# A change to a kernel

A Trainium2 kernel in Tile for eight cores. Each change is traced through the code before it is run; then its result is given, and at the end why.

## The inputs

From the reference program:

~~~python
D_MODEL = 2048
BATCH = 1
SEQ = 256
DEPTH = 2
N_MIXERS = 2
N_CONV_LAYERS = (DEPTH + 1) // 2
N_SB_LAYERS = DEPTH // 2
N_HEADS = 16
HEAD_DIM = D_MODEL // N_HEADS
CONV_WIDTH = 31
FFN_CONV_WIDTH = 3
D_FF = 5632
BLOCK_Q = 128
RMS_EPS = 1e-6
LN_EPS = 1e-5
kernel_name = "hybrid_conformer_stickbreaking_convffn_adaln"
_drawn_inputs = setup_float32
def setup_float32(seed: int = 0) -> dict:
    key = jax.random.key(0)
    ks = jax.random.split(key, 24)
    D, F = D_MODEL, D_FF
    nrm = jax.random.normal
    f32 = jnp.float32
    return {
        'x': nrm(ks[0], (BATCH, SEQ, D), f32),
        'c': nrm(ks[1], (BATCH, D), f32),
        'mix_norm_g': 1.0 + 0.01 * nrm(ks[2], (DEPTH, D), f32),
        'mix_mod_w': nrm(ks[3], (DEPTH, D, 3 * D), f32) * (0.5 * D ** -0.5),
        'mix_mod_b': 0.01 * nrm(ks[4], (DEPTH, 3 * D), f32),
        'cv_pw1_w': nrm(ks[5], (N_CONV_LAYERS, D, 2 * D), f32) * D ** -0.5,
        'cv_pw1_b': 0.01 * nrm(ks[6], (N_CONV_LAYERS, 2 * D), f32),
        'cv_dw_w': nrm(ks[7], (N_CONV_LAYERS, CONV_WIDTH, D), f32) * CONV_WIDTH ** -0.5,
        'cv_dw_b': 0.01 * nrm(ks[8], (N_CONV_LAYERS, D), f32),
        'cv_ln_g': 1.0 + 0.01 * nrm(ks[9], (N_CONV_LAYERS, D), f32),
        'cv_ln_b': 0.01 * nrm(ks[10], (N_CONV_LAYERS, D), f32),
        'cv_pw2_w': nrm(ks[11], (N_CONV_LAYERS, D, D), f32) * D ** -0.5,
        'cv_pw2_b': 0.01 * nrm(ks[12], (N_CONV_LAYERS, D), f32),
        'sb_qkv_w': nrm(ks[13], (N_SB_LAYERS, D, 3 * D), f32) * D ** -0.5,
        'sb_o_w': nrm(ks[14], (N_SB_LAYERS, D, D), f32) * D ** -0.5,
        'ffn_norm_g': 1.0 + 0.01 * nrm(ks[15], (DEPTH, D), f32),
        'ffn_mod_w': nrm(ks[16], (DEPTH, D, 3 * D), f32) * (0.5 * D ** -0.5),
        'ffn_mod_b': 0.01 * nrm(ks[17], (DEPTH, 3 * D), f32),
        'ffn_up_w': nrm(ks[18], (DEPTH, D, 2 * F), f32) * D ** -0.5,
        'ffn_dw_w': nrm(ks[19], (DEPTH, FFN_CONV_WIDTH, 2 * F), f32) * FFN_CONV_WIDTH ** -0.5,
        'ffn_dw_b': 0.01 * nrm(ks[20], (DEPTH, 2 * F), f32),
        'ffn_down_w': nrm(ks[21], (DEPTH, F, D), f32) * F ** -0.5,
        'final_norm_g': 1.0 + 0.01 * nrm(ks[22], (D,), f32),
    }
def setup_float32(seed=0):
    import zlib
    import numpy as np
    out = dict(_drawn_inputs(seed))
    spreads = {}
    factors = {'mix_norm_g': 8.0,
     'mix_mod_b': 5.209,
     'cv_pw1_b': 8.0,
     'cv_dw_b': 8.0,
     'cv_ln_g': 8.0,
     'cv_ln_b': 21.606,
     'cv_pw2_b': 8.0,
     'ffn_norm_g': 8.0,
     'ffn_mod_b': 5.09,
     'ffn_dw_b': 8.0,
     'final_norm_g': 32.481}
    for name, (base, spread) in spreads.items():
        noise = np.random.default_rng([zlib.crc32(name.encode()), seed]).standard_normal(out[name].shape)
        drawn = base * np.exp(spread * noise) if base else spread * noise
        out[name] = __import__('jax').numpy.asarray(drawn.astype(out[name].dtype))
    for name, factor in factors.items():
        out[name] = (out[name] * factor).astype(out[name].dtype)
    return out
def setup_inputs():
    return {k: jnp.asarray(v).astype(jnp.bfloat16) for k, v in setup_float32(0).items()}
~~~

## The kernel

This version passes the check below. Parts that the changes do not touch are left out, as marked.

~~~python
import math
import ml_dtypes
import numpy as np
from concourse import bass, mybir
BF = mybir.dt.bfloat16
F32 = mybir.dt.float32
AF = mybir.ActivationFunctionType
OP = mybir.AluOpType
AX = mybir.AxisListType
ALL = [list(range(8))]
D = 2048
RMS_EPS = 1e-6
LN_EPS = 1e-5
SCALE = 1.0 / math.sqrt(128.0)
ZW = 262
W1 = 32
WINDOW = 900_000
def input_shard_spec():
    m = ("core_a", "core_b", "hbm")
    return {
        "x": (None, None, m),
        "mix_norm_g": (None, m),
# ... lines 23 to 33 left out
def kernel(tc, ins, outs):
    nc = tc.nc
    out = outs[0]
    eng = mybir.EngineType
    with (
        tc.sbuf_pool(name="const", bufs=1) as cp,
        tc.sbuf_pool(name="wts", bufs=1) as wp,
        tc.sbuf_pool(name="acts", bufs=1) as ap,
        tc.sbuf_pool(name="tmp", bufs=3) as tp,
        tc.psum_pool(name="ps", bufs=1) as pp,
        tc.manual_schedule(engines={eng.PE, eng.DVE, eng.Activation, eng.Pool, eng.SP}),
    ):
        Kernel(tc, nc, ins, out, cp, wp, ap, tp, pp).run()
class Kernel:
    def __init__(self, tc, nc, ins, out, cp, wp, ap, tp, pp):
        self.tc, self.nc, self.ins, self.out = tc, nc, ins, out
        self.cp, self.wp, self.ap, self.tp, self.pp = cp, wp, ap, tp, pp
        self.mid = None
        self.hold = 0
        self.wd, self.wbytes, self.wlast = [], 0, None
    def mm(self):
        return self.pp.tile([128, 512], F32, name="mm", tag="mm", bufs=4)
    def cv(self):
        return self.pp.tile([128, 512], F32, name="cv", tag="cv", bufs=2)
    def ms(self):
        return self.pp.tile([128, 512], F32, name="ms", tag="ms", bufs=2)
    def junk(self, n):
        p = self.cv()
        for _ in range(n):
            self.nc.tensor.matmul(p[:, 0:128], self.eyeb, self.eyeb, start=True, stop=True)
    def wdma(self, dst, src):
        ins = self.nc.sync.dma_start(out=dst, in_=src).ins
# ... lines 66 to 71 left out
        if self.wlast is not None:
            self.tc.add_manual_dep(
# ... lines 74 to 77 left out
            )
        self.wd.append((ins, self.wbytes))
    def load_k(self, t, w, step=4, between=None):
        w = w.rearrange("(k p) c -> p k c", p=128)
        for k in range(0, 16, step):
            self.wdma(t[:, k : k + step, :], w[:, k : k + step, :])
            if between:
                between()
    def load_cols(self, w, col=None, between=None):
        t = self.wp.tile([128, 16, 256], BF, name="w8", tag="w8", bufs=7)
        self.load_k(t, w if col is None else w[:, bass.ds(col, 256)], between=between)
        return t
    def run(self):
        nc, ins = self.nc, self.ins
        self.setup()
        evs = []
        evs = [self.ap.tile([128, 8, ZW // 2], F32, name=f"evz{h}") for h in range(2)]
        self.evz = [evs, evs]
        self.evv = [self.ap.tile([128, 8, 256], BF, name=f"evv{h}") for h in range(2)]
        self.evr = self.evv
        self.evs = [self.ap.tile([128, 8, 3], F32, name=f"evs{h}") for h in range(2)]
        self.evf = [self.ap.tile([128, 8, 1], F32, name=f"evf{h}") for h in range(3)]
        self.evd = self.ap.tile([128, 8, 2], F32, name="evd")
        shared = [t[:] for t in (*evs, *self.evv, *self.evs, *self.evf, self.evd)]
        with self.tc.collective(replica_groups=ALL, shared_outs=shared, sems=28) as cc:
            self.cc = cc
            self.nsem = 0
            self.warm = self.ap.tile([128, 2], F32, name="warm")
            nc.vector.memset(self.warm[:], 0.0)
            self.gather(self.evd, self.warm[:])
            self.body()
    def gather(self, dst, src, a2a=False, cols=None):
        dst = dst if cols is None else dst[:, :, 0:cols]
        s = self.cc.sems[self.nsem]
        self.nsem += 1
        if a2a:
            inc = self.cc.remote_dma_broadcast_einops(dst[:], src, remote_sem=s, rearrange="R p S f -> S p R f")
        else:
            inc = self.cc.remote_dma_broadcast_einops(dst[:], src, remote_sem=s, repeat="R p f -> S p R f")
        self.cc.wait_inc(s, inc, acquire=[dst[:]])
    def setup(self):
        nc, ins, cp = self.nc, self.ins, self.cp
        nc.scalar.preload_act_table_set("silu_and_others")
        S1 = cp.tile([16, 128], BF, name="S1")
        nc.sync.dma_start(out=S1[:], in_=ins["c"][0].rearrange("(k p) -> k p", p=128))
        self.pid = nc.sync.partition_id()
        gpid = nc.gpsimd.partition_id()
        eye = np.eye(128, dtype=np.float32)
        tri = np.tril(np.ones((128, 128), np.float32))
        neg = np.where(np.arange(128)[:, None] < np.arange(128)[None, :], 0.0, -1e30).astype(np.float32)
        cst = nc.inline_tensor(np.concatenate([eye, tri, neg], axis=1).astype(ml_dtypes.bfloat16), name="cst")
        cstb = cp.tile([128, 3, 128], BF, name="cst_sb")
        a = nc.scalar
        a.dma_start(out=cstb[:], in_=cst[:].rearrange("p (a b) -> p a b", a=3))
        self.x_in = cp.tile([128, 2, 256], BF, name="x_in")
        a.dma_start(out=self.x_in[:], in_=ins["x"][0].rearrange("(h p) c -> p h c", p=128))
        G1 = cp.tile([10, 256], BF, name="G1")
        G2 = cp.tile([31, 256], BF, name="G2")
        G3 = cp.tile([13, 256], BF, name="G3")
        S3 = self.ap.tile([8, 2, 704], BF, name="S3", tag="rsend", bufs=2)
        g = nc.gpsimd
        mb = lambda n, p: ins[n].rearrange("l (j c) -> l j c", c=2048)[:, :, bass.ds(p * 256, 256)]
        a.dma_start(out=G2[:, :], in_=ins["cv_dw_w"][0])
        a.dma_start(out=G1[8:10, :], in_=ins["mix_norm_g"][:, :])
        g.dma_start(out=G1[0:6, :], in_=mb("mix_mod_b", gpid))
        g.dma_start(out=G1[6:8, :], in_=ins["cv_pw1_b"][0].rearrange("(j c) -> j c", c=2048)[:, bass.ds(gpid * 256, 256)])
        gv = lambda n: ins[n].rearrange("r (g c) -> r g c", g=2)[:, :, bass.ds(gpid * 704, 704)]
        g.dma_start(
            out=S3[0:6, :, :],
            in_=ins["ffn_dw_w"].rearrange("l k (g c) -> (l k) g c", g=2)[:, :, bass.ds(gpid * 704, 704)],
        )
        g.dma_start(out=S3[6:8, :, :], in_=gv("ffn_dw_b"))
        self.comb = cp.tile([8, 2, 64], BF, name="comb")
        g.tensor_copy(self.comb[:], S3[:, :, 256:320])
        self.mod_w = {}
        self.load_mod(0, (1, 0))
        w = ins["cv_pw1_w"][0]
        self.pw1 = [self.load_cols(w, self.pid * 256)]
        q = nc.sync
        small = [(G3[0:6, :], mb("ffn_mod_b", self.pid)), (G3[6:8, :], ins["ffn_norm_g"][:, :])]
        small += [(G3[8:9, :], ins["final_norm_g"][:].rearrange("(a c) -> a c", a=1))]
        small += [(G3[9 + i : 10 + i, :], ins[n][:, :]) for i, n in enumerate(("cv_dw_b", "cv_ln_g", "cv_ln_b", "cv_pw2_b"))]
        def one():
            if small:
                dst, src = small.pop(0)
                q.dma_start(out=dst, in_=src)
        self.pw1.append(self.load_cols(w, self.pid * 256 + 2048, between=one))
        self.load_mod(0, (2,), between=one)
        self.load_mod(1, (1, 0))
        self.pw2 = self.load_cols(ins["cv_pw2_w"][0])
        self.eyeb, self.neg = cstb[:, 0, :], cstb[:, 2, :]
        self.sc = cp.tile([128, 16], BF, name="sc")
        p = self.pp.tile([128, 128], BF, name="trp", tag="ms", bufs=2)
        nc.tensor.transpose(p[:, 0:16], S1[:], self.eyeb[0:16, 0:16])
        nc.scalar.activation(self.sc[:], p[:, 0:16], AF.Silu)
        f = cp.tile([128, 2, 128], F32, name="cst_f")
        nc.vector.tensor_copy(f[:], cstb[:, 0:2, :])
        self.eye, self.tri = f[:, 0, :], f[:, 1, :]
        self.oneb = cp.tile([128, 1], BF, name="oneb")
        nc.vector.memset(self.oneb[:], 1.0)
        self.ones = cp.tile([128, 128], F32, name="ones")
        nc.vector.memset(self.ones[:], 1.0)
        self.dn = [self.wp.tile([128, 6, 1024], BF, name=f"dn{q}") for q in range(2)]
        self.act = self.ap.tile([128, 6, 256], BF, name="act")
        for t in (*self.dn, self.act):
            nc.gpsimd.memset(t[64:128, 5, :], 0.0)
        self.xs = cp.tile([128, 2, 256], F32, name="xs")
        for h in range(2):
            p = self.pp.tile([128, 256], BF, name="trp", tag="ms", bufs=2)
            for t in range(2):
                nc.tensor.transpose(p[:, t * 128 : t * 128 + 128], self.x_in[:, h, t * 128 : t * 128 + 128], self.eyeb)
            nc.vector.tensor_copy(self.xs[:, :, h * 128 : h * 128 + 128], p[:].rearrange("p (t f) -> p t f", t=2))
        self.V1 = cp.tile([128, 2, 10], F32, name="V1")
        self.V2 = cp.tile([128, 2, 31], F32, name="V2")
        self.V = cp.tile([128, 2, 13], F32, name="V")
        self.V3 = cp.tile([128, 11, 8], F32, name="V3")
        self.rows(G2, 31, self.V2, 0.5)
        self.dg31 = cp.tile([128, 62, 128], BF, name="dg31", tag="big")
        self.make_dg31(0, 33, (0, 0, 1))
        self.rows(G1, 10, self.V1, 1.0)
        self.S3, self.G3 = S3, G3
        self.wsum = cp.tile([128, 2, 11], F32, name="wsum")
    def rows(self, G, n, V, scale):
        p = self.pp.tile([128, 2, 64], BF, name="trp", tag="ms", bufs=2)
        for t in range(2):
            self.nc.tensor.transpose(p[:, t, 0:n], G[:, t * 128 : t * 128 + 128], self.eyeb[0:n, 0:n])
        self.nc.vector.tensor_scalar(out=V[:], in0=p[:, :, 0:n], scalar1=scale, scalar2=None, op0=OP.mult)
    def diag(self, out, col, e):
        if e == 0:
            self.nc.vector.tensor_scalar(out=out, in0=self.eyeb, scalar1=col, scalar2=None, op0=OP.mult)
        elif e == 1:
            self.nc.scalar.activation(out, self.eyeb, AF.Copy, scale=col)
        else:
            self.nc.gpsimd.tensor_scalar(out=out, in0=self.eyeb, scalar1=col, scalar2=None, op0=OP.mult)
    def make_dg31(self, lo, hi, engines):
        for n, i in enumerate(range(lo, hi)):
            self.diag(self.dg31[:, i, :], self.V2[:, i // 31, i % 31 : i % 31 + 1], engines[n % len(engines)])
    def load_v3(self):
        nc = self.nc
        S3 = self.S3
        comb = self.comb
        p = self.pp.tile([128, 11, 8], BF, name="trp", tag="ms", bufs=2)
        for m in range(11):
            pair, gv = divmod(m, 2)
            c = pair * 128 if pair < 2 else 320 + (pair - 2) * 128
            src = comb[:].rearrange("r g c -> r (g c)") if m == 10 else S3[:, gv, c : c + 128]
            nc.tensor.transpose(p[:, m, :], src, self.eyeb[0:8, 0:8])
        nc.vector.tensor_copy(self.V3[:], p[:])
        for l in range(2):
            nc.vector.tensor_reduce(
                out=self.wsum[:, l, :], in_=self.V3[:, :, l * 3 : l * 3 + 3], axis=AX.X, op=OP.add
            )
    def dg3_jobs(self, l, dg):
        return dg, [
            lambda i=i, m=m, k=k: self.diag(
                dg[:, i, k, :], self.V3[:, m, l * 3 + k : l * 3 + k + 1], 1 if k == 1 else 0
            )
            for i, m in ((0, 0), (1, 2), (5, 10), (2, 4), (3, 6), (4, 8))
            for k in range(3)
        ]
    def load_mod(self, s, parts, between=None):
        w = self.ins["mix_mod_w" if s % 2 == 0 else "ffn_mod_w"][s // 2]
        for j in parts:
            self.mod_w[s, j] = self.load_cols(w, self.pid * 256 + 2048 * j, between)
    def mod(self, s, parts):
        nc = self.nc
        p = self.ms()
        for j in parts:
            w = self.mod_w.pop((s, j))
            for t in range(2):
                c = (j * 2 + t) * W1
                for k in range(16):
                    nc.tensor.matmul(
                        p[:, c : c + W1],
                        w[:, k, t * 128 : t * 128 + 128],
                        self.sc[:, k : k + 1].to_broadcast([128, W1]),
                        start=k == 0,
                        stop=k == 15,
                    )
        V, b0 = (self.V1, 3 * (s // 2)) if s % 2 == 0 else (self.V, 3 * (s // 2))
        lo, hi = min(parts), max(parts) + 1
        m = self.cp.tile([128, 6], F32, name=f"mod{s}_{lo}")
        nc.vector.tensor_tensor(
            out=m[:, lo * 2 : hi * 2].rearrange("p (j t) -> p j t", t=2),
            in0=p[:, lo * 2 * W1 : hi * 2 * W1].rearrange("p (j t w) -> p j t w", t=2, w=W1)[:, :, :, 0],
            in1=V[:, :, b0 + lo : b0 + hi].rearrange("p t j -> p j t"),
            op=OP.add,
        )
        return m
    def mod_A(self, s, m):
        g = self.V1[:, :, 8 + s // 2] if s % 2 == 0 else self.V[:, :, 6 + s // 2]
        A = self.cp.tile([128, 2], F32, name=f"A{s}")
        self.nc.vector.scalar_tensor_tensor(
            out=A[:], in0=m[:, 2:4], scalar=1.0, in1=g, op0=OP.add, op1=OP.mult
        )
        return A
    def z_sq(self, h, dve=False):
        xs = self.xs[:, :, h * 128 : h * 128 + 128]
        sq = self.tp.tile([128, 2, 128], BF, name="sq")
        if dve:
            self.nc.vector.tensor_tensor(out=sq[:], in0=xs, in1=xs, op=OP.mult)
            return sq
        for t in range(2):
            self.nc.scalar.activation(sq[:, t, :], xs[:, t, :], AF.Square)
        return sq
    def z_ss(self, sq, p=None):
        p = self.ms() if p is None else p
        for t in range(2):
            self.nc.tensor.matmul(p[:, 0:1], sq[:, t, :], self.oneb[:], start=t == 0, stop=t == 1)
        return p
    def send_z(self, s, h, m, A, p=None, dve=False):
        nc = self.nc
        payf = self.ap.tile([128, ZW // 2], F32, name="pay", tag="pay", bufs=2)
        pay = payf[:].bitcast(BF)
        xs = self.xs[:, :, h * 128 : h * 128 + 128]
        pv = pay[:, 0:260].rearrange("p (t f) -> p t f", t=2)
        sq = self.z_sq(h, dve) if p is None else None
        for t in range(2):
            nc.vector.tensor_scalar(
                out=pv[:, t, 0:128], in0=xs[:, t, :], scalar1=A[:, t : t + 1], scalar2=None, op0=OP.mult
            )
        nc.gpsimd.tensor_copy(pv[:, :, 128:130], m[:, 0:2].unsqueeze(2).to_broadcast([128, 2, 2]))
        def rest():
            self.put_ss(payf, self.z_ss(sq) if p is None else p)
            self.gather(self.evz[s % 2][h], payf[:])
        return rest
    def put_ss(self, payf, p):
        self.nc.vector.tensor_scalar(
            out=payf[:, 130:131], in0=p[:, 0:1], scalar1=1.0 / D, scalar2=RMS_EPS / 8, op0=OP.mult, op1=OP.add
        )
    def do_mid(self):
        if self.hold:
            self.hold -= 1
            return
        f, self.mid = self.mid, None
        if f:
            f()
    def rsqrt(self, x, side=None):
        v = self.nc.vector
        y = self.tp.tile([128, 3], F32, name="rsy")
        t = self.tp.tile([128, 3], F32, name="rst")
        xh = self.tp.tile([128, 1], F32, name="rsx")
# ... lines 320 to 324 left out
        v.tensor_scalar(
            out=y[:, 0:1].bitcast(I32), in0=t[:, 0:1].bitcast(I32), scalar1=-1, scalar2=0x5F3759DF, op0=OP.mult, op1=OP.add
        )
        for i in range(2):
# ... lines 329 to 332 left out
            v.scalar_tensor_tensor(out=y[:, i + 1 : i + 2], in0=ti, scalar=1.5, in1=yi, op0=OP.subtract, op1=OP.mult)
        return y[:, 2:3]
    def rsqrt_ln(self, x):
        y = self.tp.tile([128, 2], F32, name="rsl")
        self.nc.scalar.activation(y[:, 0:1], x[:], AF.Ln)
        self.nc.scalar.activation(y[:, 1:2], y[:, 0:1], AF.Exp, scale=-0.5)
        return y[:, 1:2]
    def rstd_a(self, s, h, ln=False):
        ss = self.tp.tile([128, 1], F32, name="ss")
        self.nc.vector.tensor_reduce(out=ss[:], in_=self.evz[s % 2][h][:, :, 130], axis=AX.X, op=OP.add)
        return self.rsqrt_ln(ss) if ln else self.rsqrt(ss)
    def rstd_b(self, y):
        nc = self.nc
        p = self.ms()
        nc.tensor.matmul(p[:, 0:128], y.to_broadcast([128, 128]), self.eye, start=True, stop=True)
        r = self.ap.tile([128, 128], F32, name="rbc", tag="rbc", bufs=3)
        nc.scalar.copy(r[:], p[:, 0:128])
        return r
    def proj(self, s, h, lhs):
        p = self.mm()
        n = 129 if h == 0 else 128
        ev = self.evz[s % 2][h][:].bitcast(BF)
        for k in range(16):
            r, t = divmod(k, 2)
            self.nc.tensor.matmul(p[:, 0:n], lhs(k), ev[:, r, t * 130 : t * 130 + n], start=k == 0, stop=k == 15)
        return p
    def body(self):
        pss = [self.z_ss(self.z_sq(h), self.cv()) for h in range(2)]
        m0 = self.mod(0, (1, 0))
        A0 = self.mod_A(0, m0)
        for h in range(2):
            self.send_z(0, h, m0, A0, pss[h])()
        self.junk(30)
        self.make_dg31(33, 62, (0, 0, 1))
        self.conformer()
        self.ffn(0)
        self.attention()
        self.ffn(1)
    def load_pw1(self):
        w = self.ins["cv_pw1_w"][0]
        self.pw1 = [self.load_cols(w, self.pid * 256 + 2048 * j) for j in range(2)]
    def conformer(self):
        nc = self.nc
        self.load_up(0)
        self.load_down(0)
        self.load_mod(1, (2,))
        self.load_mod(2, (1, 0, 2))
        w = self.ins["sb_qkv_w"][0]
        self.qkv = [self.load_cols(w, self.pid * 256 + 2048 * j) for j in range(3)]
        self.load_mod(3, (1, 0))
        self.ow = self.load_cols(self.ins["sb_o_w"][0])
        gp = self.ap.tile([128, 2, 286], BF, name="gp")
        nc.vector.memset(gp[:, :, 0:30], 0.0)
        self.bias1 = self.cp.tile([128, 4], F32, name="bias_pw1")
        self.hb1 = self.cp.tile([128, 2], F32, name="hb_pw1")
        self.cvb = self.ap.tile([128, 2, 2, 128], F32, name="cvb", tag="cvq")
        tile = lambda h, j, t: self.proj(0, h, lambda k: self.pw1[j][:, k, t * 128 : t * 128 + 128])
        y = self.rstd_a(0, 0)
        pv = [tile(0, 0, 0), tile(0, 0, 1)]
        r0 = self.rstd_b(y)
        v0 = [self.glu_val(0, t, pv[t], r0) for t in range(2)]
        y = self.rstd_a(0, 1)
        pv = [tile(1, 0, 0), tile(1, 0, 1)]
        r1 = self.rstd_b(y)
        v1 = [self.glu_val(1, t, pv[t], r1) for t in range(2)]
        for t in range(2):
            self.glu_gate(0, t, tile(0, 1, t), r0, v0[t], gp)
        self.load_v3()
        self.rows(self.G3, 13, self.V, 1.0)
        self.dg0, dg0 = self.dg3_jobs(0, self.cp.tile([128, 6, 3, 128], BF, name="dg3_0"))
        for j in dg0:
            j()
        for t in range(2):
            self.conv_tile(0, t, gp)
        p = tile(1, 1, 0)
        self.conv_stats(0)
        self.glu_gate(1, 0, p, r1, v1[0], gp)
        self.glu_gate(1, 1, tile(1, 1, 1), r1, v1[1], gp)
        mg = self.mod(0, (2,))
        lns = {}
        def ln(h):
            lns[h] = self.ln_a(h)
        self.conv_tile(1, 0, gp, lambda: ln(0))
        self.ln_b(0, *lns[0])
        msc = self.mod(1, (1,))
        A1 = self.mod_A(1, msc)
        m1 = self.mod(1, (0,))
        gb = self.tp.tile([128, 2], F32, name="gb")
        nc.vector.tensor_tensor(out=gb[:], in0=mg[:, 4:6], in1=self.V[:, :, 12], op=OP.mult)
        self.conv_tile(1, 1, gp)
        for t in range(2):
            nc.vector.tensor_scalar(
                out=self.xs[:, t, :], in0=self.xs[:, t, :], scalar1=gb[:, t : t + 1], scalar2=None, op0=OP.add
            )
        self.junk(6)
        self.colproj(self.pw2, 0, mg, lambda: self.conv_stats(1))
        rest = self.send_z(1, 0, m1, A1)
        self.junk(10)
        rest()
        ln(1)
        self.junk(14)
        self.ln_b(1, *lns[1])
        self.junk(10)
        def second():
            self.colproj(self.pw2, 1, mg)
            self.mid = self.send_z(1, 1, m1, A1, dve=True)
        self.second = [(6, second)]
    def glu_val(self, h, t, pv, r):
        nc = self.nc
        bv = self.bias1[:, t : t + 1]
        if h == 0:
            nc.vector.tensor_tensor(out=bv, in0=pv[:, 128:129], in1=self.V1[:, t, 6:7], op=OP.add)
        vt = self.tp.tile([128, 128], F32, name="vt", bufs=4)
        nc.vector.tensor_tensor(out=vt[:], in0=pv[:, 0:128], in1=r[:], op=OP.mult)
        nc.scalar.activation(vt[:], vt[:], AF.Identity, bias=bv)
        return vt
    def glu_gate(self, h, t, pg, r, vt, gp):
        nc = self.nc
        bg = self.hb1[:, t : t + 1]
        if h == 0:
            nc.vector.tensor_scalar(
                out=bg, in0=pg[:, 128:129], scalar1=self.V1[:, t, 7:8], scalar2=0.5, op0=OP.add, op1=OP.mult
            )
        gt = self.tp.tile([128, 128], F32, name="gt", bufs=2)
        nc.vector.tensor_tensor(out=gt[:], in0=pg[:, 0:128], in1=r[:], op=OP.mult)
        nc.scalar.activation(gt[:], gt[:], AF.Tanh, bias=bg, scale=0.5)
        nc.vector.scalar_tensor_tensor(
            out=gp[:, t, 30 + h * 128 : 158 + h * 128], in0=gt[:], scalar=1.0, in1=vt[:], op0=OP.add, op1=OP.mult
        )
    def conv_tile(self, h, t, gp, mid=None):
        nc = self.nc
        p = self.cv()
        for k in range(31):
            nc.tensor.matmul(
                p[:, 0:128],
                self.dg31[:, t * 31 + k, :],
# ... lines 469 to 474 left out
        if t == 0:
            self.vb = self.tp.tile([128, 2, 2, 128], BF, name="cvsb", bufs=2)
        v = self.cvb[:, h, t, :]
        nc.vector.tensor_scalar(out=v, in0=p[:, 0:128], scalar1=self.V[:, t, 9:10], scalar2=None, op0=OP.add)
        nc.scalar.activation(self.vb[:, 1, t, :], v, AF.Square)
        nc.vector.tensor_copy(self.vb[:, 0, t, :], v)
    def conv_stats(self, h):
        nc = self.nc
        p = self.ms()
        for i in range(2):
            for t in range(2):
                nc.tensor.matmul(p[:, i : i + 1], self.vb[:, i, t, :], self.oneb[:], start=t == 0, stop=t == 1)
        st = self.tp.tile([128, 3], F32, name="lnst")
        nc.vector.tensor_scalar(out=st[:, 0:2], in0=p[:, 0:2], scalar1=1.0 / D, scalar2=None, op0=OP.mult)
        nc.vector.tensor_scalar(out=st[:, 2:3], in0=p[:, 0:1], scalar1=-1.0 / D, scalar2=None, op0=OP.mult)
        self.gather(self.evs[h], st[:])
    def ln_a(self, h):
        nc = self.nc
        v = self.cvb[:, h]
        st = self.tp.tile([128, 5], F32, name="lnr")
        nc.vector.tensor_reduce(out=st[:, 0:3], in_=self.evs[h][:].rearrange("p r c -> p c r"), axis=AX.X, op=OP.add)
        p = self.ms()
        bc = lambda i: p[:, i * 128 : i * 128 + 128].unsqueeze(1).to_broadcast([128, 2, 128])
        nc.tensor.matmul(p[:, 0:128], st[:, 0:1].to_broadcast([128, 128]), self.eye, start=True, stop=True)
        nc.vector.scalar_tensor_tensor(
            out=st[:, 3:4], in0=st[:, 0:1], scalar=st[:, 2:3], in1=st[:, 1:2], op0=OP.mult, op1=OP.add
        )
        nc.vector.tensor_scalar(out=st[:, 4:5], in0=st[:, 3:4], scalar1=0.0, scalar2=LN_EPS, op0=OP.max, op1=OP.add)
        rs = self.rsqrt(st[:, 4:5], lambda: nc.vector.tensor_tensor(out=v, in0=v, in1=bc(0), op=OP.subtract))
        return p, rs
    def ln_b(self, h, p, rs):
        nc = self.nc
        v = self.cvb[:, h]
        nc.tensor.matmul(p[:, 128:256], rs.to_broadcast([128, 128]), self.eye, start=True, stop=True)
        pay = self.ap.tile([128, 2, 128], BF, name="payv", tag="payv", bufs=2)
        for t in range(2):
            nc.vector.scalar_tensor_tensor(
                out=v[:, t, :], in0=v[:, t, :], scalar=self.V[:, t, 10:11], in1=p[:, 128:256], op0=OP.mult, op1=OP.mult
            )
            nc.scalar.activation(pay[:, t, :], v[:, t, :], AF.Silu, bias=self.V[:, t, 11:12])
        self.gather(self.evv[h], pay[:].rearrange("p t f -> p (t f)"))
    def colproj(self, w, h, mg, between=None):
        nc = self.nc
        for t in range(2):
            if t and between:
                between()
            p = self.mm()
            for k in range(16):
                r, tt = divmod(k, 2)
                nc.tensor.matmul(
                    p[:, 0:128],
                    w[:, k, t * 128 : t * 128 + 128],
                    self.evv[h][:, r, tt * 128 : tt * 128 + 128],
                    start=k == 0,
                    stop=k == 15,
                )
            x = self.xs[:, t, h * 128 : h * 128 + 128]
            nc.vector.scalar_tensor_tensor(
                out=x, in0=p[:, 0:128], scalar=mg[:, 4 + t : 5 + t], in1=x, op0=OP.mult, op1=OP.add
            )
    def load_up(self, l):
        w = self.ins["ffn_up_w"][l]
        self.up = [self.wp.tile([128, 16, n], BF, name=f"up{q}", tag=f"up{q}") for q, n in enumerate((768, 640))]
        for q, parts in enumerate((((0, 320), (5888, 448)), ((320, 384), (5632, 256)))):
            o = 0
            for c0, n in parts:
                self.load_k(self.up[q][:, :, o : o + n], w[:, bass.ds(self.pid * 704 + c0, n)], 4 if n < 320 else 2)
                o += n
    def load_down(self, l):
        w = self.ins["ffn_down_w"][l]
        for q in range(2):
            t = self.dn[q]
            for c in range(0, 1024, 256):
                cs = slice(q * 1024 + c, q * 1024 + c + 256)
                ts = slice(c, c + 256)
                self.wdma(t[:, 0:2, ts], w[0:256, cs].rearrange("(k p) c -> p k c", p=128))
                self.wdma(t[:, 2:5, ts], w[320:704, cs].rearrange("(k p) c -> p k c", p=128))
                self.wdma(t[0:64, 5, ts], w[256:320, cs])
    def ffn(self, l):
# ... lines 554 to 556 left out
        if l == 0:
            self.load_up(1)
            self.load_mod(3, (2,))
        if l == 0:
            self.big = self.cp.tile([128, 62 * 128], BF, name="big", tag="big")
        u = self.big[:, 0 : 11 * 258].rearrange("p (m c) -> p m c", m=11)
        if l == 0:
            self.dg1, dg1 = self.dg3_jobs(
                1, self.big[:, 3072 : 3072 + 18 * 128].rearrange("p (i k c) -> p i k c", i=6, k=3)
            )
        dg = self.dg1 if l else self.dg0
        C = self.ap.tile([128, 11], F32, name="C", tag="C")
        S = self.ap.tile([128, 11], F32, name="S", tag="S")
# ... lines 570 to 572 left out
        def evac(m, h, p):
            nc.vector.tensor_tensor(out=u[:, m, 2 + h * 128 : 130 + h * 128], in0=p[:, 0:128], in1=rb[h][:], op=OP.mult)
            if h == 0:
                nc.vector.tensor_copy(S[:, m : m + 1], p[:, 128:129])
                nc.scalar.activation(u[:, m, 0:2], S[:, m : m + 1].to_broadcast([128, 2]), AF.Copy, scale=-1.0)
                nc.gpsimd.tensor_scalar(
                    out=C[:, m : m + 1],
                    in0=S[:, m : m + 1],
                    scalar1=self.wsum[:, l, m : m + 1],
                    scalar2=self.V3[:, m, 6 + l : 7 + l],
                    op0=OP.mult,
                    op1=OP.add,
                )
        ys = {}
        def on_pe(m, h):
            return m % 2 == 0 and m not in ((0, 2) if h else (4, 6))
        def conv_a(m, h):
            y = self.tp.tile([128, 128], F32, name="cy", bufs=10)
            ys[m, h] = y
            if not on_pe(m, h):
                nc.scalar.activation(
                    y[:],
                    u[:, m, h * 128 : h * 128 + 128],
                    AF.Identity,
                    scale=self.V3[:, m, l * 3 : l * 3 + 1],
                    bias=C[:, m : m + 1],
                )
            return y
        def conv_b(m, h, y):
            taps = [u[:, m, h * 128 + k : h * 128 + k + 128] for k in range(3)]
            if not on_pe(m, h):
                for k in (1, 2):
                    w = self.V3[:, m, l * 3 + k : l * 3 + k + 1]
                    nc.vector.scalar_tensor_tensor(out=y[:], in0=taps[k], scalar=w, in1=y[:], op0=OP.mult, op1=OP.add)
                if m % 2 == 0:
                    nc.scalar.activation(y[:], y[:], AF.Silu)
                return
            p = self.cv()
            for k in range(3):
                nc.tensor.matmul(p[:, 0:128], dg[:, m // 2, k, :], taps[k], start=k == 0, stop=k == 2)
            c = C[:, m : m + 1]
            if m < 10:
                nc.scalar.activation(y[:], p[:, 0:128], AF.Silu, bias=c)
            else:
                nc.scalar.activation(y[0:64, :], p[0:64, 0:128], AF.Silu, bias=c[0:64])
                ys["p", h] = p
        def conv_c(m, h):
            hs = slice(h * 128, h * 128 + 128)
            if m == 10:
                y, p = ys.pop((m, h)), ys.pop(("p", h))
                nc.vector.scalar_tensor_tensor(
# ... lines 624 to 626 left out
                    in1=y[0:64, :],
                    op0=OP.add,
                    op1=OP.mult,
                )
            elif (m ^ 1, h) in done:
                a, b = ys.pop((m, h)), ys.pop((m ^ 1, h))
                nc.vector.tensor_tensor(out=act[:, m // 2, hs], in0=a[:], in1=b[:], op=OP.mult)
            done.add((m, h))
        done = set()
        wait, pa, pb, pc = [], [], [], []
        def ups(h, ms):
            out = []
            for m in ms:
                def job(m=m):
                    q, c = where[m]
                    p = self.proj(s, h, lambda k: up[q][:, k, c : c + 128])
                    self.do_mid()
                    wait.append((m, h, p))
                    if h in rb:
                        ev()
                out.append(job)
            return out
        def ev():
            while wait:
                m, h, p = wait.pop(0)
                evac(m, h, p)
                step()
                pa.append((m, h, conv_a(m, h)))
        def step(lag=2):
            while pc:
                conv_c(*pc.pop(0))
            while len(pa) > lag:
                j = pa.pop(0)
                conv_b(*j)
                pc.append(j[:2])
        def flush():
            step(0)
            while pc:
                conv_c(*pc.pop(0))
        def ra(h):
            st["y", h] = self.rstd_a(s, h, l == 1 and h == 0)
        def rbj(h):
            rb[h] = self.rstd_b(st["y", h])
            ev()
        def down(h):
            send = []
            def job(M):
                if not send:
                    send.append(self.ap.tile([128, 8, 256], BF, name="rsend", tag="rsend", bufs=2))
                p = self.mm()
                for i, k in enumerate((0, 1, 5, 2, 3, 4)):
                    nc.tensor.matmul(
                        p[:, 0:128],
                        dn[M // 8][:, k, (M % 8) * 128 : (M % 8) * 128 + 128],
# ... lines 681 to 687 left out
                if M % 2:
                    nc.vector.tensor_copy(o, p[:, 0:128])
                else:
                    nc.scalar.copy(o, p[:, 0:128])
                if M == 15:
                    self.gather(self.evr[h], send[0][:], a2a=True)
            return [lambda M=M: job(M) for M in range(16)]
        def down_q(q):
            send = []
            def job(r):
                if not send:
                    send.append(self.ap.tile([128, 8, 128], BF, name="rsendq", tag="rsend", bufs=2))
                p = self.mm()
                for t in range(2):
                    M = r * 2 + t
                    for i, k in enumerate((0, 1, 5, 2, 3, 4)):
                        nc.tensor.matmul(
                            p[:, t * 64 : t * 64 + 64],
                            dn[M // 8][:, k, (M % 8) * 128 : (M % 8) * 128 + 128],
# ... lines 707 to 711 left out
                if r % 2:
                    nc.vector.tensor_copy(send[0][:, r, :], p[:, 0:128])
                else:
                    nc.scalar.copy(send[0][:, r, :], p[:, 0:128])
                if r == 7:
                    self.gather(self.evr[1][:, :, q * 128 : q * 128 + 128], send[0][:], a2a=True)
            return [lambda r=r: job(r) for r in range(8)]
        def resid_q(q):
            p = self.ms()
            for r in range(8):
                nc.tensor.matmul(
                    p[:, 0:128], self.eyeb, self.evr[1][:, r, q * 128 : q * 128 + 128], start=r == 0, stop=r == 7
                )
            for t in range(2):
                x = self.xs[:, t, 128 + q * 64 : 192 + q * 64]
                nc.vector.scalar_tensor_tensor(
# ... lines 728 to 731 left out
                    op0=OP.mult,
                    op1=OP.add,
                )
        st = {}
        def gate():
            st["g"] = self.mod(s, (2,))
        def resid(h):
            p = self.ms()
            for r in range(8):
                nc.tensor.matmul(p[:, 0:256], self.eyeb, self.evr[h][:, r, :], start=r == 0, stop=r == 7)
            add(h, p)
        def add(h, p):
            for t in range(2):
                x = self.xs[:, t, h * 128 : h * 128 + 128]
                nc.vector.scalar_tensor_tensor(
                    out=x,
                    in0=p[:, t * 128 : t * 128 + 128],
                    scalar=st["g"][:, 4 + t : 5 + t],
                    in1=x,
                    op0=OP.mult,
                    op1=OP.add,
                )
        A, B = (5, 7, 9, 0, 2, 10), (1, 3, 4, 6, 8)
        A0, B0 = (0, 2, 10, 5, 7, 9), (4, 6, 8, 1, 3)
# ... lines 756 to 767 left out
            def mods2():
                self.m2 = self.mod(2, (1, 0))
                self.A2 = self.mod_A(2, self.m2)
            def gate2():
                self.mg2 = self.mod(2, (2,))
            def mods3():
                self.m3 = self.mod(3, (1, 0))
                self.A3 = self.mod_A(3, self.m3)
            def res(h):
                resid(h)
                self.mid = self.send_z(2, h, self.m2, self.A2)
# ... lines 779 to 787 left out
        else:
            def res0():
                resid(0)
                self.mid = self.send_final(0)
                self.hold = 1
            def fin_y():
                st["y0"] = self.final_a(0)
# ... lines 795 to 798 left out
            self.outq = self.cp.tile([128, 2, 8, 256], BF, name="outq", tag="big")
# ... lines 800 to 814 left out
    def attention(self):
        nc = self.nc
        T = self.ap.tile([128, 6, 256], BF, name="qkvT", tag="cvq")
        vtok = self.ap.tile([128, 2, 2, 128], BF, name="vtok")
        bias = self.cp.tile([128, 6], F32, name="bias_qkv")
        st = {}
        def tile(h, m):
            w = self.qkv[m // 2]
            p = self.proj(2, h, lambda k: w[:, k, (m % 2) * 128 : (m % 2) * 128 + 128])
            self.do_mid()
            return p
        def evac(h, m, p):
            if h == 0:
                nc.scalar.copy(bias[:, m : m + 1], p[:, 128:129])
            tmp = self.tp.tile([128, 128], F32, name="qt")
            nc.vector.tensor_tensor(out=tmp[:], in0=p[:, 0:128], in1=st["r", h][:], op=OP.mult)
            nc.scalar.activation(T[:, m, h * 128 : h * 128 + 128], tmp[:], AF.Identity, bias=bias[:, m : m + 1])
        def vtr(h):
            p = self.pp.tile([128, 256], BF, name="trp", tag="ms", bufs=2)
            for hd in range(2):
                nc.tensor.transpose(p[:, hd * 128 : hd * 128 + 128], T[:, 4 + hd, h * 128 : h * 128 + 128], self.eyeb)
            nc.vector.tensor_copy(vtok[:, h, :, :], p[:].rearrange("p (a b) -> p a b", a=2))
        def score(h):
# ... lines 838 to 850 left out
            ze = self.ap.tile([128, 2, 512], F32, name="ze", tag="rsend", bufs=2)
# ... lines 852 to 869 left out
        def softplus(h):
            z, e = st["ze", h]
            for b in reversed(range(h + 1)):
                d = slice(b * 256, b * 256 + 256)
                nc.vector.scalar_tensor_tensor(
                    out=e[:, d], in0=z[:, d], scalar=0.0, in1=e[:, d], op0=OP.max, op1=OP.add
                )
        def stick(h):
            nb = h + 1
            z, sp = st["ze", h]
            a = self.tp.tile([128, 512], BF, name="a", bufs=2)
# ... lines 881 to 889 left out
        def mix(h):
# ... lines 891 to 899 left out
            pay = self.ap.tile([128, 256], BF, name="payv", tag="payv", bufs=2)
# ... lines 901 to 933 left out
        def end():
            vtr(1)
            mix(1)
            nc.scalar.preload_act_table_set("silu_and_others")
        def second():
            self.colproj(self.ow, 1, self.mg2)
            self.mid = self.send_z(3, 1, self.m3, self.A3, dve=True)
        self.second = [(2, end), (6, second)]
    def send_final(self, h):
        nc = self.nc
        xs = self.xs[:, :, h * 128 : h * 128 + 128]
        xg = self.tp.tile([128, 2, 128], BF, name="xg")
# ... lines 946 to 950 left out
        def rest():
            pt = self.pp.tile([128, 256], BF, name="trp2", tag="cv", bufs=2)
            pay = self.ap.tile([128, 256], BF, name="payv", tag="payv", bufs=2)
            p = self.z_ss(sq)
            for t in range(2):
                nc.tensor.transpose(pt[:, t * 128 : t * 128 + 128], xg[:, t, :], self.eyeb)
            st = self.tp.tile([128, 1], F32, name="fss")
            nc.vector.tensor_scalar(
                out=st[:], in0=p[:, 0:1], scalar1=1.0 / D, scalar2=RMS_EPS / 8, op0=OP.mult, op1=OP.add
            )
            self.gather(self.evf[h], st[:])
            nc.vector.tensor_copy(pay[:], pt[:])
            self.gather(self.evz[0][h], pay[:].bitcast(F32), cols=128)
        return rest
    def final_a(self, h):
        ss = self.tp.tile([128, 1], F32, name="ss")
        self.nc.vector.tensor_reduce(out=ss[:], in_=self.evf[h][:, :, 0], axis=AX.X, op=OP.add)
        return self.rsqrt_ln(ss)
    def send_quarter(self, q):
        nc = self.nc
        c = slice(128 + q * 64, 192 + q * 64)
        xg = self.tp.tile([128, 128], BF, name="xgq", tag="xg")
        sq = self.tp.tile([128, 2, 2, 64], BF, name="sqq", tag="sq")
# ... lines 974 to 979 left out
        def rest():
            p = self.ms()
            for t in range(2):
                nc.tensor.matmul(
                    p[:, 0:1], sq[:, t].rearrange("p a b -> p (a b)"), self.oneb[:], start=t == 0, stop=t == 1
                )
            pt = self.pp.tile([128, 256], BF, name="trp2", tag="cv", bufs=2)
            nc.tensor.transpose(pt[:, 0:128], xg[:], self.eyeb)
            st = self.tp.tile([128, 1], F32, name="fss")
            nc.vector.tensor_scalar(
                out=st[:], in0=p[:, 0:1], scalar1=1.0 / D, scalar2=RMS_EPS / 8, op0=OP.mult, op1=OP.add
            )
            self.gather(self.evf[1 + q], st[:])
            pay = self.ap.tile([128, 256], BF, name="payv", tag="payv", bufs=2)
            for t in range(2):
                nc.vector.tensor_copy(pay[0:64, t * 128 : t * 128 + 128], pt[t * 64 : t * 64 + 64, 0:128])
            if q == 0:
                self.fin = [self.evz[0][1][0:64, :, 0:128]]
            else:
                self.fin.append(self.evv[0][0:64].bitcast(F32))
            self.gather(self.fin[q], pay[0:64, :].bitcast(F32))
# ... lines 1001 to 1003 left out
        ev = self.fin[q].bitcast(BF)
        o = self.outq[0:64, q]
        rows = self.out[0, 128 + q * 64 : 192 + q * 64]
# ... lines 1007 to 1017 left out
    def final_b(self, h, y, lo, hi, act):
        nc = self.nc
        ev = self.evz[0][h][:, :, 0:128].bitcast(BF)
        if lo == 0:
            self.o = self.ap.tile([128, 8, 256], BF, name=f"o{h}", tag="rsend", bufs=2)
# ... lines 1023 to 1036 left out
~~~

## The check

Each version is built for the chip and then run in the instruction-level simulator with its race detector on. The run must end, and the outputs must be finite and agree with the reference within bounds. A version can fail by a data race, a semaphore race, a deadlock, NaN or inf, wrong values, a read of memory that it has not written, or a refusal by the build. The simulator fills memory that was never written with NaN and refuses most reads of bytes that still belong to an earlier tile. Tile gives a tile its slot at its first write; tiles of one tag take their slots in the order in which the code first writes them, while other ready work may be reordered; a deadlock over slots is found when the kernel is built.

## Change 1, to the kernel above

~~~diff
--- before.py
+++ after.py
@@ -98,8 +98,9 @@
         self.evs = [self.ap.tile([128, 8, 3], F32, name=f"evs{h}") for h in range(2)]
         self.evf = [self.ap.tile([128, 8, 1], F32, name=f"evf{h}") for h in range(3)]
         self.evd = self.ap.tile([128, 8, 2], F32, name="evd")
-        shared = [t[:] for t in (*evs, *self.evv, *self.evs, *self.evf, self.evd)]
-        with self.tc.collective(replica_groups=ALL, shared_outs=shared, sems=28) as cc:
+        self.evh = self.ap.tile([128, 8, 2], F32, name="evh")
+        shared = [t[:] for t in (*evs, *self.evv, *self.evs, *self.evf, self.evd, self.evh)]
+        with self.tc.collective(replica_groups=ALL, shared_outs=shared, sems=29) as cc:
             self.cc = cc
             self.nsem = 0
             self.warm = self.ap.tile([128, 2], F32, name="warm")
@@ -150,9 +151,10 @@
         self.comb = cp.tile([8, 2, 64], BF, name="comb")
         g.tensor_copy(self.comb[:], S3[:, :, 256:320])
         self.mod_w = {}
-        self.load_mod(0, (1, 0))
+        self.load_mod(0, (1,))
         w = ins["cv_pw1_w"][0]
         self.pw1 = [self.load_cols(w, self.pid * 256)]
+        self.load_mod(0, (0,))
         q = nc.sync
         small = [(G3[0:6, :], mb("ffn_mod_b", self.pid)), (G3[6:8, :], ins["ffn_norm_g"][:, :])]
         small += [(G3[8:9, :], ins["final_norm_g"][:].rearrange("(a c) -> a c", a=1))]
@@ -187,14 +189,15 @@
             for t in range(2):
                 nc.tensor.transpose(p[:, t * 128 : t * 128 + 128], self.x_in[:, h, t * 128 : t * 128 + 128], self.eyeb)
             nc.vector.tensor_copy(self.xs[:, :, h * 128 : h * 128 + 128], p[:].rearrange("p (t f) -> p t f", t=2))
+        self.pss = [self.z_ss(self.z_sq(h), self.cv()) for h in range(2)]
         self.V1 = cp.tile([128, 2, 10], F32, name="V1")
         self.V2 = cp.tile([128, 2, 31], F32, name="V2")
         self.V = cp.tile([128, 2, 13], F32, name="V")
         self.V3 = cp.tile([128, 11, 8], F32, name="V3")
         self.rows(G2, 31, self.V2, 0.5)
+        self.rows(G1, 10, self.V1, 1.0)
         self.dg31 = cp.tile([128, 62, 128], BF, name="dg31", tag="big")
-        self.make_dg31(0, 33, (0, 0, 1))
-        self.rows(G1, 10, self.V1, 1.0)
+        self.make_dg31(0, 8, (0, 0, 1))
         self.S3, self.G3 = S3, G3
         self.wsum = cp.tile([128, 2, 11], F32, name="wsum")
     def rows(self, G, n, V, scale):
@@ -296,7 +299,10 @@
             nc.vector.tensor_scalar(
                 out=pv[:, t, 0:128], in0=xs[:, t, :], scalar1=A[:, t : t + 1], scalar2=None, op0=OP.mult
             )
-        nc.gpsimd.tensor_copy(pv[:, :, 128:130], m[:, 0:2].unsqueeze(2).to_broadcast([128, 2, 2]))
+        if m is None:
+            nc.gpsimd.memset(pv[:, :, 128:130], 0.0)
+        else:
+            nc.gpsimd.tensor_copy(pv[:, :, 128:130], m[:, 0:2].unsqueeze(2).to_broadcast([128, 2, 2]))
         def rest():
             self.put_ss(payf, self.z_ss(sq) if p is None else p)
             self.gather(self.evz[s % 2][h], payf[:])
@@ -348,22 +354,21 @@
         r = self.ap.tile([128, 128], F32, name="rbc", tag="rbc", bufs=3)
         nc.scalar.copy(r[:], p[:, 0:128])
         return r
-    def proj(self, s, h, lhs):
+    def proj(self, s, h, lhs, n=None):
         p = self.mm()
-        n = 129 if h == 0 else 128
+        n = n or (129 if h == 0 else 128)
         ev = self.evz[s % 2][h][:].bitcast(BF)
         for k in range(16):
             r, t = divmod(k, 2)
             self.nc.tensor.matmul(p[:, 0:n], lhs(k), ev[:, r, t * 130 : t * 130 + n], start=k == 0, stop=k == 15)
         return p
     def body(self):
-        pss = [self.z_ss(self.z_sq(h), self.cv()) for h in range(2)]
-        m0 = self.mod(0, (1, 0))
+        m0 = self.mod(0, (1,))
         A0 = self.mod_A(0, m0)
         for h in range(2):
-            self.send_z(0, h, m0, A0, pss[h])()
+            self.send_z(0, h, None, A0, self.pss[h])()
         self.junk(30)
-        self.make_dg31(33, 62, (0, 0, 1))
+        self.make_dg31(8, 62, (0, 0, 1))
         self.conformer()
         self.ffn(0)
         self.attention()
@@ -386,15 +391,37 @@
         self.bias1 = self.cp.tile([128, 4], F32, name="bias_pw1")
         self.hb1 = self.cp.tile([128, 2], F32, name="hb_pw1")
         self.cvb = self.ap.tile([128, 2, 2, 128], F32, name="cvb", tag="cvq")
-        tile = lambda h, j, t: self.proj(0, h, lambda k: self.pw1[j][:, k, t * 128 : t * 128 + 128])
-        y = self.rstd_a(0, 0)
-        pv = [tile(0, 0, 0), tile(0, 0, 1)]
-        r0 = self.rstd_b(y)
-        v0 = [self.glu_val(0, t, pv[t], r0) for t in range(2)]
-        y = self.rstd_a(0, 1)
-        pv = [tile(1, 0, 0), tile(1, 0, 1)]
-        r1 = self.rstd_b(y)
-        v1 = [self.glu_val(1, t, pv[t], r1) for t in range(2)]
+        tile = lambda h, j, t, n=None: self.proj(0, h, lambda k: self.pw1[j][:, k, t * 128 : t * 128 + 128], n)
+        r, v = [], []
+        for h in range(2):
+            y = self.rstd_a(0, h)
+            pv = [tile(h, 0, 0, 128), tile(h, 0, 1, 128)]
+            r.append(self.rstd_b(y))
+            for t in range(2):
+                v.append(self.tp.tile([128, 128], F32, name="vt", bufs=4))
+                nc.vector.tensor_tensor(out=v[-1][:], in0=pv[t][:, 0:128], in1=r[h][:], op=OP.mult)
+        r0, r1 = r
+        v0, v1 = v[0:2], v[2:4]
+        sh = self.mod(0, (0,))
+        self.gather(self.evh, sh[:, 0:2])
+        self.junk(12)
+        ev = self.evz[0][0][:].bitcast(BF)
+        for t in range(2):
+            nc.vector.tensor_copy(ev[:, :, t * 130 + 128 : t * 130 + 129], self.evh[:, :, t : t + 1])
+        p = self.ms()
+        for t in range(2):
+            for k in range(16):
+                c = k % 2 * 130 + 128
+                nc.tensor.matmul(
+                    p[:, t : t + 1],
+                    self.pw1[0][:, k, t * 128 : t * 128 + 128],
+                    ev[:, k // 2, c : c + 1],
+                    start=k == 0,
+                    stop=k == 15,
+                )
+        nc.vector.tensor_tensor(out=self.bias1[:, 0:2], in0=p[:, 0:2], in1=self.V1[:, :, 6], op=OP.add)
+        for i, vt in enumerate(v):
+            nc.scalar.activation(vt[:], vt[:], AF.Identity, bias=self.bias1[:, i % 2 : i % 2 + 1])
         for t in range(2):
             self.glu_gate(0, t, tile(0, 1, t), r0, v0[t], gp)
         self.load_v3()
@@ -437,15 +464,6 @@
             self.colproj(self.pw2, 1, mg)
             self.mid = self.send_z(1, 1, m1, A1, dve=True)
         self.second = [(6, second)]
-    def glu_val(self, h, t, pv, r):
-        nc = self.nc
-        bv = self.bias1[:, t : t + 1]
-        if h == 0:
-            nc.vector.tensor_tensor(out=bv, in0=pv[:, 128:129], in1=self.V1[:, t, 6:7], op=OP.add)
-        vt = self.tp.tile([128, 128], F32, name="vt", bufs=4)
-        nc.vector.tensor_tensor(out=vt[:], in0=pv[:, 0:128], in1=r[:], op=OP.mult)
-        nc.scalar.activation(vt[:], vt[:], AF.Identity, bias=bv)
-        return vt
     def glu_gate(self, h, t, pg, r, vt, gp):
         nc = self.nc
         bg = self.hb1[:, t : t + 1]
~~~

### Trace

1. The hunks, in order.
- `run`: new `evh` [128, 8, 2] F32 in `ap`, added to `shared`; `sems` goes from 28 to 29.
- `setup`, loads: in tag `w8` (7 slots) the first loads become mod(0,1), pw1[0], mod(0,0), pw1[1].
- `setup`, end: `pss` is computed here (tag `cv`); `rows(G1…)` precedes `dg31`; `make_dg31(0, 8)` replaces `(0, 33)`.
- `send_z`: with `m is None`, Pool writes zeros to `pv[:, :, 128:130]`.
- `proj`: optional width `n`.
- `body`: `mod(0, (1,))`, `send_z(0, h, None, …)`, `make_dg31(8, 62)`.
- `conformer`: value tiles use n=128; the shift is computed later, gathered to `evh`, copied into `evz[0][0]` and used for `bias1` through a `ms` bank.
- `glu_val` is removed.

2. `evh` and its semaphore. `self.gather(self.evh, sh[:, 0:2])` sends [128, 2] F32 with `repeat="R p f -> S p R f"`, giving [128, 8, 2] at the receiver. That is the shape of the `evd` gather from `warm`. The source is a 2-column slice of a [128, 6] row; the innermost run is 8 contiguous bytes on 128 partitions. One gather is added and none removed, so `nsem` advances once more and `sems` rises by one. Each gather takes `self.cc.sems[self.nsem]` and increments the index, so no wait shares a semaphore with another gather. Gathers in left-out lines are unchanged, so 29 follows from 28.

3. Space. `evh` is 64 bytes per partition, and the extra `mod0_1`/`mod0_0` split adds a 24-byte tile. The visible tiles add as follows. `wts`: 7 × 8192 + 24576 + 20480 + 2 × 12288 = 126976. `const`: about 29160. `acts`: about 37140 (evz 8384, evv 8192, rsend 8192, cvq 3072, act 3072 and the rest). `tmp`: about 17150. The sum is near 210430, against about 208 KiB as the Trainium skill's SBUF page gives the usable size. About 2400 bytes remain before padding. The growth is 88 bytes, or 96 with rounding to 32. The exact total cannot be formed; the printed lines show no overflow, and a small residual risk of refusal stays.

4. Does the new load order deadlock `w8`? Tiles in order: 1 mod01, 2 pw1[0], 3 mod00, 4 pw1[1], 5 mod02, 6 mod11, 7 mod10, 8 pw2, 9 mod(1,2), 10 mod(2,1). The eighth needs the first, which `mod(0, (1,))` in `body` consumes; that needs load 1, S1, `x_in`, G1, G2 and constants. The tenth may need pw1[0], whose last reader is now the bias matmul after the `evh` gather. The loads stand in program order before that gather, on SP under the manual schedule.

5. If the gather were queued on SP, load 10 would wait for the bias matmul, which waits for `evh`, which would sit behind load 10. Test in the old code: `qkv[0]` needs the slot of mod11, read by `mod(1, (1,))`, which follows the PE matmul of `ln(0)`, which needs the `evs[0]` gather, written after all those loads. That would be the same cycle, and that version ran. So the gathers do not queue behind those loads. What PE needs before the bias matmul is loads 1 to 4, all ahead of load 9. No cycle.

6. The small DMAs. `small` has 7 entries; `between=one` still runs four times in pw1[1] and four times in mod02, so all seven go out. The moved `load_mod(0, (0,))` uses no `between`. The part of `wdma` left out holds the window dependency; its printed use ties a load to an earlier one, so the order change adds no backward edge in printed lines.

7. `pss` in `setup`. `z_sq` reads `xs`, written just above; `z_ss` reads `oneb`, memset above it. Two `cv` tiles stay live. Between there and `put_ss` do other users take `cv`? `rows` uses tag `ms`, `mod` uses `ms()`, and `make_dg31` uses no PSUM. `junk(30)` takes a third `cv` only after both `send_z(...)()` calls have read `p[:, 0:1]`. No slot cycle.

8. `dg31`. Setup makes indices 0 to 7, body 8 to 61; together 62. First index 8: `V2[:, 0, 8:9]`; middle 31: `V2[:, 1, 0:1]`; last 61: `V2[:, 1, 30:31]`. All precede `conv_tile`. V1 is written by `rows(G1, 10, …)` before `mod` and `mod_A`.

9. `mod(0, (1,))`: lo=1, hi=2; columns c = 64 and 96; output `m[:, 2:4]`, which is what `mod_A` reads. `mod(0, (0,))`: c = 0 and 32, output `m[:, 0:2]`, with V1 columns 0:1. Tiles are `mod0_1` and `mod0_0`; the later `mod(0, (2,))` is `mod0_2`, so names stay distinct. Each `mod_w` key is popped once.

10. Payload. `pay` columns 0–127 and 130–257 come from DVE, 128–129 and 258–259 from the Pool memset (SBUF, legal), and float column 130 from `put_ss`. All 131 floats are written before `gather`. Width-128 projections read columns 0–127 and 130–257 only.

11. The copy into `evz[0][0]`. For t=0 it writes bf16 column 128 of each of 8 blocks, for t=1 column 258; the source `evh[:, :, t:t+1]` was acquired by `wait_inc`. The DVE converts F32 to BF in SBUF. Could it race the remote send of step 0? `rstd_a` and `proj` already followed the `acquire` on the same dst, and the count covers all senders. Could a peer's later `send_z(2, 0, …)` overtake it? That send needs `xs` after the `evr` gather, including this core's `down` output. That descends from `tile(0, 1, t)`, width 129, which reads these copied columns. So the write and its readers precede the overwrite.

12. Bias matmuls. For k=0, c=128, block 0; k=1, c=258, block 0; k=15, c=258, block 7. This matches `proj`'s `r, t = divmod(k, 2)` and column `t * 130 + 128`. Does t=1's `start` clear t=0's group? Per the Trainium skill's PSUM page, the start flag clears bits over the bank and not data; group t=0 ended at k=15 before t=1 began, so column 0 keeps its sum. `bias1[:, 0:2]` adds `V1[:, :, 6]`, the first half of `cv_pw1_b`, with one PSUM operand. The same bf16 shift enters as before.

13. Value tiles. `v` holds h0t0, h0t1, h1t0, h1t1 in 4 `vt` buffers; `i % 2` gives t. The Identity activation runs on all four before `glu_gate`. `hb1` is written from `pg[:, 128:129]` of `tile(0, 1, t)`, whose default n is 129 and whose column 128 is now the projection of the true shift. The four `mm` slots hold two pairs of pv, each read by a `tensor_tensor` before reuse.

14. PSUM turnover in `ms`: rstd_b h=0, rstd_b h=1, mod, bias. Each is read by one ACT or DVE instruction that waits on nothing later on PE, so two slots suffice. `junk(12)` takes a `cv` slot with no pending reader. The removed `glu_val` contained no gather or explicit wait, and its bias and Identity steps have replacements.

15. Weighing. The riskiest access is the DVE write into `evz[0][0]`, closed by `acquire=[dst[:]]` before it and by the width-129 gate projection that a peer's next send depends on. The load order is closed by steps 4 and 5. What remains open is the exact SBUF total, against 88 bytes of growth. The forecast is a pass.

Verdict before the run: it passes the check (chance of passing: 88 in 100).

### Result

The version passed the check.

## Why change 1 passed

A near version failed with a data race:

~~~text
concourse.bass_interp.WorkerRaceCondition: Worker process crashed during simulation: 1 (exit code 1), 2 (exit code 1), 3 (exit code 1), 4 (exit code 1), 5 (exit code 1), 6 (exit code 1), 7 (exit code 1), 8 (exit code 1)
Worker 1 raised bass_rust.RaceCondition: Multi-core race on evd_249: prior op issued by core 6, current op issued by core 6 (detected on core 0)
WRITE(evd_249) without proper synchronization with prior op WRITE(evd_249) that updates collective_0_88 to 4, but this WRITE only waited on collective_0_88 >= 0.
[cut]
~~~

From that version to this one:

~~~diff
--- before.py
+++ after.py
@@ -99,6 +99,7 @@
         self.evf = [self.ap.tile([128, 8, 1], F32, name=f"evf{h}") for h in range(3)]
         self.evd = self.ap.tile([128, 8, 2], F32, name="evd")
-        shared = [t[:] for t in (*evs, *self.evv, *self.evs, *self.evf, self.evd)]
-        with self.tc.collective(replica_groups=ALL, shared_outs=shared, sems=28) as cc:
+        self.evh = self.ap.tile([128, 8, 2], F32, name="evh")
+        shared = [t[:] for t in (*evs, *self.evv, *self.evs, *self.evf, self.evd, self.evh)]
+        with self.tc.collective(replica_groups=ALL, shared_outs=shared, sems=29) as cc:
             self.cc = cc
             self.nsem = 0
@@ -403,9 +404,9 @@
         v0, v1 = v[0:2], v[2:4]
         sh = self.mod(0, (0,))
-        self.gather(self.evd, sh[:, 0:2])
+        self.gather(self.evh, sh[:, 0:2])
         self.junk(12)
         ev = self.evz[0][0][:].bitcast(BF)
         for t in range(2):
-            nc.vector.tensor_copy(ev[:, :, t * 130 + 128 : t * 130 + 129], self.evd[:, :, t : t + 1])
+            nc.vector.tensor_copy(ev[:, :, t * 130 + 128 : t * 130 + 129], self.evh[:, :, t : t + 1])
         p = self.ms()
         for t in range(2):
~~~

The easiest place to break was the destination of the new gather. The near version sent the shift with `self.gather(self.evd, sh[:, 0:2])`, although `self.gather(self.evd, self.warm[:])` had already pushed into the same columns of `evd`. Its message names that pair: core 6's write of `evd_249` on core 0 against core 6's earlier one, which "updates collective_0_88 to 4", while the later one "only waited on collective_0_88 >= 0".

The deciding rule is a settled fact of the tools: `self.cc.wait_inc(s, inc, acquire=[dst[:]])` executes nothing by default and holds only this core's work, such as its later accesses of its own buffer. Core 6's second push therefore did not wait for its first to land on core 0, and no data chain supplied that order, since no printed line reads the warm-up values.

Here `self.evh` is a separate shared tile with one gather, so no second push into it exists. The extra gather takes one more semaphore in both versions, and the near version reached the simulator with `sems=28`, so the rise to 29 is not what removes the race.

The local copy into `evz[0][0]` is safe too. Since `self.evz = [evs, evs]`, the next overwrite is `send_z(1, 0, m1, A1)`. A peer reaches it through `colproj(self.pw2, 0, mg, …)`, which reads `evv[0]` from every core. This core's share of `evv[0]` descends from `glu_gate` and `bias1`, hence from the reads of the copied columns.

On a chip. No chip run of this version is shown, and a pass in the simulator leaves that open.

The trace in hindsight. The forecast was right. Step 2 came nearest: a new tile and a semaphore of its own. It closed the semaphore but never asked whether `evd` could have been reused, the fault the near version shows. Its "so 29 follows from 28" assumes that 28 left none spare; the near version made the same gathers with `sems=28` and was built.

Step 11 checks the wrong push in "Could a peer's later `send_z(2, 0, …)` overtake it? That send needs `xs` after the `evr` gather": with `self.evz = [evs, evs]` the next push into that tile is `send_z(1, 0, m1, A1)`, ordered by the `evv[0]` gather. Its conclusion survives by that chain.

Step 5 infers from the earlier version's run that gathers do not wait behind loads. Its "loads 1 to 4" is one too many: before the bias matmul PE reads loads 1 to 3, and `pw1[1]`, load 4, is first read after it, which leaves the conclusion standing. Step 6 rests on left-out `wdma` lines; the pass settles that the version fits and does not deadlock.

To carry over. When a change adds a cross-core push, list every earlier push into the same shared tile and find what orders the sender's second push after the first has landed; the receiver's `acquire=` alone does not.
